# A change to a kernel

A Trainium2 kernel in raw Bass. Each change is traced through the code before it is run; then its result is given, and at the end why.

## The inputs

From the reference program:

~~~python
D_MODEL = 1024
BATCH = 1
SEQ = 1024
DEPTH = 1
N_MIXERS = 3
PLE_DIM = 256
EPS = 1e-6
ATTN_HEADS = 16
ATTN_KV_HEADS = 4
ATTN_HEAD_DIM = 64
WINDOW = 128
ATTN_BLOCK = 128
CONV_WIDTH = 31
SSM_EXPAND = 2
SSM_D_INNER = SSM_EXPAND * D_MODEL
SSM_HEAD_DIM = 64
SSM_HEADS = SSM_D_INNER // SSM_HEAD_DIM
SSM_GROUPS = 8
SSM_STATE = 128
SSM_CONV = 4
SSM_CHUNK = 128
MLP_HIDDEN = 4 * D_MODEL
kernel_name = "hybrid_swa_conformer_ssd_trunk"
~~~

The reference program's inputs, by name, type and shape:

~~~text
x: float32 [1, 1024, 1024]
p: float32 [1, 1, 1024, 256]
mix_norm_g: float32 [1, 1024]
mlp_norm_g: float32 [1, 1024]
ple_norm_g: float32 [1, 1024]
a_wqkv: float32 [1, 1024, 1536]
a_q_norm_g: float32 [1, 64]
a_k_norm_g: float32 [1, 64]
a_sinks: float32 [1, 16]
a_wo: float32 [1, 1024, 1024]
b_w_pw1: float32 [0, 1024, 2048]
b_b_pw1: float32 [0, 2048]
b_w_dw: float32 [0, 31, 1024]
b_b_dw: float32 [0, 1024]
b_ln_g: float32 [0, 1024]
b_ln_b: float32 [0, 1024]
b_w_pw2: float32 [0, 1024, 1024]
b_b_pw2: float32 [0, 1024]
c_w_in: float32 [0, 1024, 6176]
c_w_conv: float32 [0, 4, 4096]
c_b_conv: float32 [0, 4096]
c_dt_bias: float32 [0, 32]
c_A_log: float32 [0, 32]
c_D: float32 [0, 32]
c_norm_g: float32 [0, 2048]
c_w_out: float32 [0, 2048, 1024]
m_w1: float32 [1, 1024, 4096]
m_w2: float32 [1, 4096, 1024]
ple_w_proj: float32 [1, 256, 1024]
ple_w_gate: float32 [1, 1024, 1024]
~~~

## The kernel

This version passes the check below. Parts that the changes do not touch are left out, as marked.

~~~python
from contextlib import ExitStack
import concourse.bass as bass
from concourse import mybir
F32 = mybir.dt.float32
F32R = mybir.dt.float32r
ALU = mybir.AluOpType
ACT = mybir.ActivationFunctionType
AX = mybir.AxisListType
P = 128
BANK = 512
EPS = 1e-6
WO_DVE, WO_POOL = (0, 2, 4, 6), (1, 3, 5, 7)
WARM_UP = 34
HI, LO = 0, 1
PASSES = ((HI, HI), (HI, LO), (LO, HI))
MASKED = -1e30
Q8_HEAD, Q8_TAIL = range(0, 6), range(6, 8)
# ... lines 18 to 24 stand in the diff
            ("z22", (1, 0), (0, 0), ALU.subtract, ((0, 0, ALU.add), (1, 0, ALU.add))),
            ("m1", (0, 0), (1, 1), ALU.add, ((0, 0, ALU.add), (1, 1, ALU.add))),
            ("m6", (0, 0), (0, 1), ALU.add, ((1, 1, ALU.add),)),
            ("m7", (1, 0), (1, 1), ALU.add, ((0, 0, ALU.add),)))
RAW2_WB = (6, 7, 4, 5, 0, 1, 2, 3)
SPILLED = ("z11", "z22", "m1", "m2", "m5", "m6", "m7")
def trunk_layer(nc, x, p, mix_g, mlp_g, ple_g, wqkv, gq, gk, sinks, wo, w1, w2, w_proj, w_gate, out):
    T, D = x.shape
    HD = gq.shape[0]
    H = sinks.shape[0]
    QKV = wqkv.shape[1]
    KV = (QKV // HD - H) // 2
    G = H // KV
    NB = T // P
    KT = D // P
    NG = w1.shape[1] // BANK
    MT = BANK // P
    PT = p.shape[1] // P
    NC = D // BANK
    GROUPS = KV
    assert (KT, NB, G, KV, HD, NG, PT, NC) == (8, 8, 4, 4, 64, 8, 2, 2)
    U_W1 = 12
# ... lines 47 to 56 left out
    with ExitStack() as ctx:
# ... lines 58 to 63 left out
        WA_f = sb("WA_f", [P, 4, 2, 4, BANK], F32, first_wa)
# ... lines 65 to 69 left out
        wo_raw = sb("wo_raw", [P, KT, D], F32)
        RES = sb("RES", [P, NB, D], F32)
# ... lines 72 to 74 left out
        ring = sb("ring", [P, 2, D], F32)
        gain = sb("gain", [P, D], F32)
# ... lines 77 to 108 left out
        xn = sb("xn", [P, D], F32, in_a)
        xb = sb("xb", [P, D], F32, in_a)
# ... lines 111 to 116 left out
        hn = sb("hn", [P, D], F32, in_b)
        only_b = ExitStack()
        xr = sb("xr", [P, D], F32, only_b)
        sb("gap", [P, P // 2], F32, only_b)
        oT = sb("oT", [P, 2, 2, BANK], F32R, only_b)
        only_b.close()
        emb = sb("emb", [P, NB, PT * P], F32, in_b)
        act_buf = sb("act_buf", [P, 2, BANK], F32, in_b)
        in_b.close()
        sig = act_buf
        heads = {"k": kn[:], "q0": qn[:, 0:H // 2 * HD], "q8": qn[:, H // 2 * HD:H * HD]}
        wq_q = WA[:].rearrange("p (s k n) -> p s k n", s=2, k=KT)
        wq_kv = WB[:].rearrange("p (s k n) -> p s k n", s=2, k=KT)
        wo_s = WA[:].rearrange("p (s k n) -> p s k n", s=2, k=KT)
        w1_s = WB[:].rearrange("p (s k n) -> p s k n", s=2, k=KT)
        w2_s = WA[:, 0:8192].rearrange("p (s k n) -> p s k n", s=2, k=MT)
        hid = WA[:, 8192:16384].rearrange("p (s k n) -> p s k n", s=2, k=MT)
        g1_s = WA[:, 0:8192].rearrange("p (s k n) -> p s k n", s=2, k=KT)
        wp_s = WA[:, 8192:12288].rearrange("p (s k n) -> p s k n", s=2, k=PT)
        eT = WA[:, 12288:16384].rearrange("p (s k n) -> p s k n", s=2, k=PT)
        pair = [ctx.enter_context(nc.psum_tensor(f"pair{i}", [P, 2, BANK], F32)) for i in range(4)]
        ps = [pair[i // 2][:, i % 2, :] for i in range(8)]
        a_slot = (slot_ring[:], oT[:].rearrange("p a s n -> p (a s n)").rearrange("p (s k n) -> p s k n", s=2, k=4),
# ... lines 140 to 146 stand in the diff
                 "m1": RES[:, 7, :], "m2": hn[:], "m5": gain[:]}
        z_buf["m6"], z_buf["m7"] = z_buf["z12"], z_buf["z21"]
        def halves(z):
            return z.rearrange("p (m n) -> p m n", m=2)
        def z_of(i):
            th, m = i // MT, i % MT
            return halves(z_buf[f"z{m // 2 + 1}{th + 1}"])[:, m % 2, :]
        def raw_w1(g, h):
            if g % 2 == 1:
                return RES[:, 2 * h:2 * h + 2, :].rearrange("p b (k n) -> p (b k) n", n=BANK)
            return uT_f[:, h, 0:4, BANK:2 * BANK]
        def w1_quadrant(g, khalf, hhalf):
            return raw_w1(g, khalf)[:, :, hhalf * 2 * P:(hhalf + 1) * 2 * P]
# ... lines 160 to 176 stand in the diff
                 act_buf[:].rearrange("p a n -> p (a n)"), hn[:]]
        R2 = len(raw2)
        def landed(n):
            return 16 * (n // R2 + 1) + (16 if n % R2 < len(RAW2_WB) else 0)
        def row_kept(b):
            return 16 * ((U_W1 - b + 7) // 8 + 1)
        units = []
        unit_of = {}
        for t in range(STEPS):
            for what in range(2 if PRODUCTS[t // LAST][2] is None else 3):
                unit_of[t, what] = len(units)
                units.append((t, what))
        sums_of = [t for t in range(STEPS) if PRODUCTS[t // LAST][2] is not None]
        def joined(t):
            return sums_of.index(t) + 1
        def operand(t, which, s):
            k0, n0 = ((0, 1), (0, 0), (1, 1), (1, 0))[t % 4]
            return uT[:, s, 4 * k0 + 2 * which:4 * k0 + 2 * which + 2, n0 * BANK:(n0 + 1) * BANK]
        def unit(t, what):
            return raw2[unit_of[t, what] % R2].rearrange("p (k n) -> p k n", k=2)
        posts = [(j, m, i) for j in range(len(PRODUCTS)) for m in range(4) for i in range(len(PRODUCTS[j][4]))]
# ... lines 198 to 211 left out
        row_moved = [sem(f"row_moved{i}") for i in range(8)]
# ... lines 213 to 264 left out
        wo_half = sem("wo_half")
# ... lines 266 to 270 left out
        hn_ready = sem("hn_ready")
        uT_done = sem("uT_done")
        uT_hi = sem("uT_hi")
        uT_ready = sem("uT_ready")
        z_ready = sem("z_ready")
# ... lines 276 to 281 left out
        z12_part = sem("z12_part")
# ... lines 283 to 286 left out
        a_ready = sem("a_ready")
        prod_done = sem("prod_done")
        z_copied = sem("z_copied")
        z_added = sem("z_added")
        z_clipped = sem("z_clipped")
        zq_ready = sem("zq_ready")
        m_ready = {m: sem(f"{m}_ready") for m in ("m1", "m2", "m5", "m6", "m7")}
# ... lines 294 to 313 left out
        h_kept = nc.dram_tensor("h_kept", [NB, P, D], F32, kind="Internal").ap()
        hid_kept = nc.dram_tensor("hid_kept", [len(SPILLED), LAST, P, D], F32, kind="Internal").ap()
# ... lines 316 to 323 left out
        def split_to(kind, k, s):
            return {"kv": lambda: wq_kv[:, s, 2 * k:2 * k + 2, :],
                    "q0": lambda: wq_q[:, s, 2 * k:2 * k + 2, 0:BANK],
                    "q8": lambda: wq_q[:, s, 2 * k:2 * k + 2, BANK:D],
# ... lines 328 to 338 left out
        def q_heads(X, odd):
            at = 0 if X == "q0" else H // 2
            return slice(at + odd, at + H // 2, 2)
# ... lines 342 to 346 left out
        def _(sp):
# ... lines 348 to 351 left out
            for u in range(U_W1):
# ... lines 353 to 361 left out
                sp.dma_start(RES[:, u % 8, :].rearrange("p (k n) -> p k n", k=2),
                             rows_of(wqkv, u % 4, col, BANK)).then_inc(row_moved[u % 8], 16)
# ... lines 364 to 366 left out
            sp.dma_start(gain[:], mlp_g.partition_broadcast(P)).then_inc(gain_in, 16)
# ... lines 368 to 384 left out
            def spill_h(b):
                sp.wait_ge(h_added, 2 * b + 2)
                sp.dma_start(h_kept[b], RES[:, b, :]).then_inc(row_moved[b], 16)
# ... lines 388 to 392 left out
            def load_w1(g):
                for h in range(2):
                    sp.dma_start(raw_w1(g, h), w1[4 * h * P:4 * (h + 1) * P, g * BANK:(g + 1) * BANK]
                                 .rearrange("(k p) n -> p k n", p=P)).then_inc(w1_in[g % 2], 16)
            def spill(z, g):
                sp.dma_start(hid_kept[SPILLED.index(z), g], z_buf[z]).then_inc(spilled[z], 16)
            sp.wait_ge(hn_ready, 4)
            for b in range(4):
                sp.wait_ge(row_moved[b], row_kept(b))
            load_w1(1)
            sp.wait_ge(z_squared, 2)
            spill("z11", 0)
            sp.wait_ge(z_squared, 8)
            spill("z22", 0)
            sp.wait_ge(z_ready, 8)
            sp.wait_ge(t_sum, 1)
            load_w1(2)
            for m in ("m5", "m1", "m2", "m6", "m7"):
                sp.wait_ge(m_ready[m], 1)
                spill(m, 0)
            for g in range(1, LAST):
# ... lines 414 to 420 stand in the diff
                sp.wait_ge(zq_ready, 4 * (g - 1) + 3)
                spill("z11", g)
                for m in ("m1", "m6", "m5", "m7"):
                    sp.wait_ge(m_ready[m], g + 1)
                    spill(m, g)
            def load_w2(k):
                if k < 2:
                    sp.wait_ge(prod_done, NP)
                else:
                    sp.wait_ge(w_split, U_W2 + k - 1)
                sp.dma_start(ring[:, k % 2, :], w2[LAST * BANK + k * P:LAST * BANK + (k + 1) * P, :]).then_inc(ring_in[k % 2], 16)
            def load_unit(n):
                t, what = units[n]
                left, first, second, how, places = PRODUCTS[t // LAST]
                g = t % LAST
                if n < R2:
                    s, v = ((a_ready, N1), (a_ready, N1), (a_ready, NP - 2), (a_ready, NP - 2), (prod_done, NP - 2),
                            (prod_done, NP - 2), (prod_done, NP - 1), (prod_done, NP - 1), (hid_ready, 1),
                            (prod_done, NP - 3), (prod_done, NP - 3), (spilled["m2"], 16 * LAST))[n]
                    sp.wait_ge(s, v)
                else:
# ... lines 442 to 446 left out
                if what == 0:
                    sp.wait_ge(spilled[left], 16 * (g + 1))
                    src = hid_kept[SPILLED.index(left), g].rearrange("p (k n) -> p k n", k=2)
                else:
                    r, c = first if what == 1 else second
                    at = g * BANK + r * 2 * P
                    src = w2[at:at + 2 * P, c * BANK:(c + 1) * BANK].rearrange("(k p) n -> p k n", p=P)
                sp.dma_start(unit(t, what), src).then_inc(raw2_in[n % R2], 16)
            for n in range(len(units)):
# ... lines 456 to 459 left out
                if units[n] == (7, 1):
                    sp.wait_ge(hid_ready, 4)
                    sp.wait_ge(spilled["m1"], 16 * LAST)
                    sp.wait_ge(spilled["m6"], 16 * LAST)
                    sp.wait_ge(spilled["m7"], 16 * LAST)
                    for b in (4, 5, 6, 7, 0, 1, 2, 3):
                        sp.dma_start(RES[:, b, :], h_kept[b]).then_inc(h_back, 16)
                    sp.wait_ge(spilled["m5"], 16 * LAST)
                    sp.dma_start(gain[:], ple_g.partition_broadcast(P)).then_inc(gain_in, 16)
# ... lines 469 to 484 left out
            for s in range(NB * NC):
                c, b = s // NB, s % NB
                sp.wait_ge(out_ready, s + 1)
                sp.dma_start(out[b * P:(b + 1) * P, c * BANK:(c + 1) * BANK],
                             RES[:, b, c * BANK:(c + 1) * BANK]).then_inc(out_done, 16)
            sp.wait_ge(out_done, 16 * NB * NC)
        @block.gpsimd
        def _(pool):
# ... lines 493 to 498 left out
            def row_norm(squares, var_sem, rstd_sem, b):
                stand(pool, squares, b + 1)
                pool.tensor_scalar(row_var[:], row_ssq[:], 1.0 / D, EPS, ALU.mult, ALU.add).then_inc(var_sem, 1)
# ... lines 502 to 539 left out
            def wo_lo_unit(k):
                pool.wait_ge(wo_hi, k + 1)
                pool.tensor_tensor(wo_s[:, LO, k, :], wo_raw[:, k, :], wo_s[:, HI, k, :].bitcast(F32),
# ... lines 543 to 597 left out
        def _(act):
            def hi_unit(u, kind, k, free=()):
                for s, v in free:
                    wait(act, s, v)
                if isinstance(u, int) and u < U_W1:
                    act.wait_ge(row_moved[u % 8], 16 * (u // 8 + 1))
                    raw = RES[:, u % 8, :]
# ... lines 605 to 607 left out
                dst = split_to(kind, k, HI)
                nc.scalar.activation(dst, shaped(raw, dst), ACT.Copy).then_inc(w_hi, 1)
            def wo_hi_unit(k):
                act.wait_ge(projected["q8"], NB)
                act.wait_ge(wb_in[k], 16)
                nc.scalar.activation(wo_s[:, HI, k, :], wo_raw[:, k, :], ACT.Copy).then_inc(wo_hi, 1)
# ... lines 614 to 617 left out
            def xT_hi_half(b, hf):
                act.wait_ge(xT_done, 2 * b + (1 + hf))
                wait(act, projected["q8"], b)
                nc.scalar.activation(xT[:, HI, 4 * hf:4 * hf + 4, :], tr_bank[hf][:].rearrange("p (k n) -> p k n", k=4),
# ... lines 622 to 643 left out
            def v_hi_part(b):
# ... lines 645 to 648 left out
                nc.scalar.activation(values(1, HI), vnext[:].rearrange("p (v d) -> p v d", v=KV),
                                     ACT.Copy).then_inc(v_hi, 1)
            def k_hi_part(b):
# ... lines 652 to 655 left out
                nc.scalar.activation(kT[:, HI, :, 1, :], ps[6][:].rearrange("p (a n) -> p a n", a=KV),
                                     ACT.Copy, scale=gk_col[:]).then_inc(T_hi["k"], 1)
            def q_hi_part(X, b, odd):
                act.wait_ge(turned[X], b + 1)
                wait(act, scores_ready, 8 * b + (-4 if X == "q0" else 0))
                rows = q_rows(odd, HI)
# ... lines 662 to 672 left out
            def pT_hi_part(t):
                for kt in range(2):
                    act.wait_ge(probs_turned, 2 * t + (1 + kt))
                    wait(act, pv_done, t)
                    nc.scalar.activation(pT[:, HI, kt, :], pT_bank[kt][:], ACT.Copy).then_inc(pT_hi, 1)
            def attention_out(n, j):
# ... lines 679 to 681 left out
                dst = RES[:].rearrange("p b n -> p (b n)")[:, bass.ds(n * D + j * 2 * P, 2 * P)]
# ... lines 683 to 726 left out
            def oT_hi_half(b, hf):
# ... lines 728 to 732 left out
                wait(act, wo_half, 2 * b + (hf - 1))
                src = RES[:].rearrange("p b n -> p (b n)")[:, bass.ds(b * D + hf * BANK, BANK)]
                nc.scalar.activation(oT[:, hf, HI, :], src, ACT.Copy).then_inc(oT_hi, 1)
            act.dma_start(gain[:], mix_g.partition_broadcast(P)).then_inc(gain_in, 16)
# ... lines 737 to 772 left out
            def h_squares(b, summed_sem, base, bb):
                act.wait_ge(attended, NB * GROUPS)
                wait(act, uT_done, 2 * bb)
                stand(act, summed_sem, base + 2 * b + 2)
                src = RES[:].rearrange("p b n -> p (b n)")[:, bass.ds(b * D, D)]
                nc.scalar.activation(hn[:], src, ACT.Square, accum_out=row_ssq[:]).then_inc(h_squared, 1)
            def uT_hi_part(b, bb, banks):
                for hf in range(2):
                    act.wait_ge(pv_done, NB * GROUPS)
                    act.wait_ge(uT_done, 2 * bb + (hf + 1))
                    nc.scalar.activation(uT[:, HI, 4 * hf:4 * hf + 4, bass.ds(b * P, P)],
# ... lines 784 to 787 left out
                    oT_hi_half(b + 1, 0)
                    oT_hi_half(b + 1, 1)
                uT_hi_part(b - 2, b - 2, b_banks(odd))
                h_squares(b - 1, h_added, 0, b - 1)
            h_squares(0, h_added, 0, 0)
            for k in range(2):
                hi_unit(U_W1 + k, "w1", k, [(wo_lo, len(WO_DVE)), (wo_lo_pool, len(WO_POOL))])
            step(2, False)
            with act.Fori(0, (NB - 4) // 2) as i:
                step(2 * i + 3, True)
                step(2 * i + 4, False)
            for k in range(2, 4):
                hi_unit(U_W1 + k, "w1", k)
            step(NB - 1, True, last=True)
            def relu(i):
                act.wait_ge(z_ready, i + 1)
                act.wait_ge(h_added, 2 * NB)
                if i // 2 in (1, 2, 3):
                    b = i // 2 + 3
                    act.wait_ge(row_moved[b], row_kept(b))
                    act.wait_ge(hn_ready, b + 1)
# ... lines 809 to 814 stand in the diff
                if i in (0, 5, 6):
                    act.wait_ge(w1_in[g % 2], 32 * ((g + 1) // 2))
                else:
                    act.wait_ge(a_sum, summed_by(g, i))
                if q == 0:
                    act.wait_ge(w_split, U_W2)
                elif q == 1:
                    act.wait_ge(wo_half, 2 * NB)
                elif q < 4:
                    act.wait_ge(z_ready, 8)
                else:
                    act.wait_ge(prod_done, q - 3)
                nc.scalar.activation(a_slot[q % 4][:, HI], a_source(g, i), ACT.Copy).then_inc(a_hi, 1)
            def take(q):
                g, i = group_of(q)
                if i not in (0, 1, 2, 6):
                    return
                act.wait_ge(prod_done, q + 1)
                y, z = pair[2 if g % 2 == 1 else 3], pair[0]
                if i == 0:
                    act.wait_ge(m_ready["m1"], g)
                    act.wait_ge(m_ready["m5"], g)
                    act.wait_ge(m_ready["m6"], g)
                    act.wait_ge(spilled["z11"], 16 * g)
                    nc.scalar.activation(halves(z_buf["z11"]), y[:], ACT.Copy).then_inc(z_copied, 1)
                if i == 1:
                    act.wait_ge(m_ready["m7"], g)
                    act.wait_ge(spilled["z22"], 16 * g)
                    nc.scalar.activation(halves(z_buf["z22"]), z[:], ACT.Copy).then_inc(z_copied, 1)
                if i == 2:
                    act.wait_ge(spilled["m6"], 16 * g)
                    nc.scalar.activation(halves(z_buf["z12"]), y[:], ACT.Copy).then_inc(z_copied, 1)
                if i == 6:
                    act.wait_ge(spilled["m7"], 16 * g)
                    nc.scalar.activation(halves(z_buf["z21"]), y[:], ACT.Relu).then_inc(z_clipped, 1)
            def op_hi_part(t):
                for which in range(2):
# ... lines 852 to 855 left out
                        act.wait_ge(raw2_in[n % R2], landed(n))
                    if t < 4:
                        act.wait_ge(*((a_ready, N1 * (LAST - 1)), (prod_done, NP - 6), (prod_done, NP - 3),
                                      (prod_done, NP - 1))[t])
                    else:
                        act.wait_ge(step_done, t - 3)
                    nc.scalar.activation(operand(t, which, HI), unit(t, which), ACT.Copy).then_inc(op_hi, 1)
            for i in range(2 * MT):
                if i == 0:
                    act.wait_ge(wo_half, 2 * NB)
                relu(i)
                if i == 0:
                    uT_hi_part(NB - 2, NB - 2, b_banks(False))
                    h_squares(NB - 1, h_added, 0, NB - 1)
                if i == 1:
                    uT_hi_part(NB - 1, NB - 1, b_banks(True))
                if i == 4:
                    t_hi_part(T1)
                if i == 5:
                    t_hi_part(T2)
                if i == 6:
# ... lines 877 to 890 stand in the diff
                    op_hi_part(q - NP + 2)
            take(NP - 1)
            def z_hi_part(n):
                act.wait_ge(prod_done, NP)
                act.wait_ge(zq_ready, 4 * LAST)
                h, th = n % 2, n // 2
                nc.scalar.activation(hid[:, HI, 2 * h:2 * h + 2, th * BANK:(th + 1) * BANK],
                                     halves(z_buf[f"z{h + 1}{th + 1}"]), ACT.Copy).then_inc(hid_hi, 1)
            for t in range(STEPS):
                if t + 2 < STEPS:
                    op_hi_part(t + 2)
                if t < 4:
                    z_hi_part(t)
                elif t < 8:
                    hi_unit(U_W2 + t - 4, "w2", t - 4)
            def uT_hi_part_d(b):
                uT_hi_part(b, NB + b, d_banks(b % 2))
            for a in range(NB):
                if a % 2 == 0:
                    hi_unit(U_GATE0 + a // 2, "w1", a // 2, [(op_ready, 2 * STEPS)])
                if a >= 1:
# ... lines 912 to 922 left out
            for q in range(4):
                act.wait_ge(emb_turned, q + 1)
                act.wait_ge(w2_done, 2 * NB)
                nc.scalar.activation(eT[:, HI, q // 2, (q % 2) * BANK:(q % 2 + 1) * BANK], ps[q][:],
# ... lines 927 to 934 left out
        def _(dve):
            def lo_unit(u, kind, k):
                raw = RES[:, u % 8, :] if isinstance(u, int) and u < U_W1 else ring[:, k % 2, :]
                dst, top = split_to(kind, k, LO), split_to(kind, k, HI)
                dve.wait_ge(w_hi, u + 1)
                nc.vector.tensor_tensor(dst, shaped(raw, dst), top.bitcast(F32), ALU.subtract).then_inc(w_split, 1)
            def x_norm(b):
                dve.wait_ge(x_rstd, b + 1)
                nc.vector.scalar_tensor_tensor(out=xn[:], in0=xb[:], scalar=row_rstd[:], in1=gain[:],
                                               op0=ALU.mult, op1=ALU.mult).then_inc(xn_ready, 1)
            def xT_lo_half(b, hf):
                dve.wait_ge(xT_hi, 2 * b + (1 + hf))
                nc.vector.tensor_tensor(xT[:, LO, 4 * hf:4 * hf + 4, :], tr_bank[hf][:].rearrange("p (k n) -> p k n", k=4),
                                        xT[:, HI, 4 * hf:4 * hf + 4, :].bitcast(F32),
# ... lines 949 to 972 left out
            def k_lo_part(b):
                dve.wait_ge(T_hi["k"], b + 1)
                nc.vector.scalar_tensor_tensor(
                    out=kT[:, LO, :, 1, :], in0=ps[6][:].rearrange("p (a n) -> p a n", a=KV),
                    scalar=gk_col[:], in1=kT[:, HI, :, 1, :].bitcast(F32), op0=ALU.mult,
                    op1=ALU.subtract).then_inc(T_ready["k"], 1)
            def q_lo_part(X, b, odd):
                high, low = q_rows(odd, HI), q_rows(odd, LO)
# ... lines 981 to 985 left out
            def v_lo_part(b):
# ... lines 987 to 989 left out
                nc.vector.tensor_tensor(values(LO), vnext[:].rearrange("p (v d) -> p v d", v=KV),
                                        values(HI).bitcast(F32), ALU.subtract).then_inc(v_ready, 1)
# ... lines 992 to 1020 left out
            def pT_lo_part(t):
                for kt in range(2):
                    dve.wait_ge(pT_hi, 2 * t + (1 + kt))
                    nc.vector.tensor_tensor(pT[:, LO, kt, :], pT_bank[kt][:], pT[:, HI, kt, :].bitcast(F32),
# ... lines 1025 to 1068 left out
            flat = RES[:].rearrange("p b n -> p (b n)")
            def wo_lo_unit(k):
                dve.wait_ge(wo_hi, k + 1)
                nc.vector.tensor_tensor(wo_s[:, LO, k, :], wo_raw[:, k, :], wo_s[:, HI, k, :].bitcast(F32),
                                        ALU.subtract).then_inc(wo_lo, 1)
            def oT_lo_half(b, hf):
                dve.wait_ge(oT_hi, 2 * b + (hf + 1))
                nc.vector.tensor_tensor(oT[:, hf, LO, :], flat[:, bass.ds(b * D + hf * BANK, BANK)],
                                        oT[:, hf, HI, :].bitcast(F32), ALU.subtract).then_inc(oT_ready, 1)
# ... lines 1078 to 1111 left out
            def add_attention(b, odd):
                dve.wait_ge(wo_half, 2 * b + 2)
                dve.wait_ge(xr_in, 16 * b + 16)
                dve.wait_ge(oT_ready, 2 * b + 2)
                for c in range(NC):
                    nc.vector.tensor_tensor(flat[:, bass.ds(b * D + c * BANK, BANK)], ps[2 * odd + c][:],
                                            xr[:, c * BANK:(c + 1) * BANK], ALU.add).then_inc(h_added, 1)
            def h_norm(b, bb, gains):
                dve.wait_ge(gain_in, 16 * gains)
                dve.wait_ge(h_rstd, bb + 1)
                nc.vector.scalar_tensor_tensor(out=hn[:], in0=flat[:, bass.ds(b * D, D)], scalar=row_rstd[:],
                                               in1=gain[:], op0=ALU.mult, op1=ALU.mult).then_inc(hn_ready, 1)
            def uT_lo_part(b, bb, banks):
                for hf in range(2):
                    dve.wait_ge(uT_hi, 2 * bb + (hf + 1))
                    nc.vector.tensor_tensor(uT[:, LO, 4 * hf:4 * hf + 4, bass.ds(b * P, P)],
                                            banks[hf][:].rearrange("p (k n) -> p k n", k=4),
                                            uT[:, HI, 4 * hf:4 * hf + 4, bass.ds(b * P, P)].bitcast(F32),
# ... lines 1130 to 1156 left out
            def t1_first():
                dve.wait_ge(wo_half, 2 * NB)
                dve.wait_ge(uT_ready, 2 * NB)
                nc.vector.tensor_tensor(tsum[T1], u(HI, 0, 1), u(HI, 0, 0), ALU.subtract).then_inc(t_step, 1)
# ... lines 1161 to 1166 left out
            def t2_first():
                dve.wait_ge(t_sum, 1)
                nc.vector.tensor_tensor(tsum[T2], u(HI, 1, 1), tsum[T1], ALU.subtract).then_inc(t_step, 1)
            def t2_second():
                dve.wait_ge(t_step, 3)
                nc.vector.tensor_tensor(tsum[T2], tsum[T2], u(LO, 1, 1), ALU.add).then_inc(t_sum, 1)
            def t3_first():
                dve.wait_ge(t_sum, 2)
                nc.vector.tensor_tensor(tsum[T3], tsum[T2], u(HI, 0, 0), ALU.subtract).then_inc(t_step, 1)
            def t3_second():
                dve.wait_ge(t_step, 5)
                nc.vector.tensor_tensor(tsum[T3], tsum[T3], u(LO, 0, 0), ALU.subtract).then_inc(t_sum, 1)
            def t4_first():
                dve.wait_ge(t_sum, 2)
                nc.vector.tensor_tensor(tsum[T4], u(HI, 1, 0), tsum[T2], ALU.subtract).then_inc(t_step, 1)
            def t4_second():
                dve.wait_ge(t_step, 5)
                nc.vector.tensor_tensor(tsum[T4], tsum[T4], u(LO, 1, 0), ALU.add).then_inc(t_sum, 1)
            def t_lo_part(j):
                dve.wait_ge(t_hi, j + 1)
                nc.vector.tensor_tensor(t_s[:, j, LO], tsum[j], t_s[:, j, HI].bitcast(F32),
                                        ALU.subtract).then_inc(t_ready, 1)
            def a_sum_part(g, i):
                if i not in (1, 2, 3, 4):
                    return
# ... lines 1192 to 1199 stand in the diff
                    add = nc.vector.tensor_tensor(dst, a_source(g, 1), w1_quadrant(g, 0, 0), ALU.subtract)
                if i == 3:
# ... lines 1202 to 1218 stand in the diff
                dve.wait_ge(a_hi, q + 1)
                nc.vector.tensor_tensor(a_slot[q % 4][:, LO], a_source(g, i), a_slot[q % 4][:, HI].bitcast(F32),
                                        ALU.subtract).then_inc(a_ready, 1)
            def join_chains(q):
                g, i = group_of(q)
                name, place = joined_after(q)
                if name is None:
                    return
                dve.wait_ge(prod_done, q + 1)
                y, z, x = pair[2 if g % 2 == 1 else 3], pair[0], pair[1]
                buf = halves(z_buf[name])
                if name == "z21":
# ... lines 1231 to 1241 stand in the diff
                name, place = joined_after(q)
                if name in (None, "z21"):
                    return
                dve.wait_ge(z_added, 3 * (g - 1) + place)
                buf = z_buf[name]
                nc.vector.scalar_tensor_tensor(out=buf, in0=buf, scalar=0.0, in1=buf, op0=ALU.max,
                                               op1=ALU.mult).then_inc(zq_ready, 1)
            def sum_quadrants(m, g):
                x, y, op = {"m1": ("z11", "z22", ALU.add), "m2": ("z12", "z22", ALU.add),
                            "m5": ("z11", "z21", ALU.add), "m6": ("z12", "z11", ALU.subtract),
                            "m7": ("z21", "z22", ALU.subtract)}[m]
# ... lines 1253 to 1263 stand in the diff
                    return
                for what in (1, 2):
                    n = unit_of[t, what]
                    dve.wait_ge(raw2_in[n % R2], landed(n))
                nc.vector.tensor_tensor(unit(t, 1), unit(t, 1), unit(t, 2), PRODUCTS[t // LAST][3]).then_inc(b_joined, 1)
            def op_lo_part(t):
                for which in range(2):
                    dve.wait_ge(op_hi, 2 * t + which + 1)
# ... lines 1272 to 1277 stand in the diff
                    h_norm(NB - 1, NB - 1, 2)
                if i == 1:
                    uT_lo_part(NB - 1, NB - 1, b_banks(True))
                if i == 2:
                    t1_first()
                    t1_second()
                if i == 3:
                    t1_third()
                    t2_first()
                if i == 4:
                    t2_second()
                    t_lo_part(T1)
                if i == 5:
                    early_sums()
# ... lines 1292 to 1327 stand in the diff
                if place == 6 and g < LAST:
                    sum_quadrants("m2", g)
                if place == 0 and q > 0:
                    sum_quadrants("m5", g - 1)
                if place == 1 and q > N1:
                    sum_quadrants("m7", g - 1)
                if q >= NP - 3:
                    join_w2(q - NP + 3)
            join_chains(NP - 1)
            def z_lo_part(n):
                h, th = n % 2, n // 2
                dst, top = (hid[:, s, 2 * h:2 * h + 2, th * BANK:(th + 1) * BANK] for s in (LO, HI))
                dve.wait_ge(hid_hi, n + 1)
                nc.vector.tensor_tensor(dst, halves(z_buf[f"z{h + 1}{th + 1}"]), top.bitcast(F32),
                                        ALU.subtract).then_inc(hid_ready, 1)
            def post(n):
                b, c, op = post_tile(n)
                dve.wait_ge(step_done, (posts[n][0] + 1) * LAST)
                earlier = [x for x in range(n) if post_tile(x)[0:2] == (b, c)]
                if earlier:
                    dve.wait_ge(posted, earlier[-1] + 1)
# ... lines 1349 to 1352 left out
                nc.vector.tensor_tensor(RES[:, b, cols], RES[:, b, cols], bank[:], op).then_inc(posted, 1)
# ... lines 1354 to 1367 left out
            def add_group(b, c):
# ... lines 1369 to 1372 left out
                nc.vector.tensor_tensor(RES[:, b, cols], ps[4 + a % 4][:], RES[:, b, cols],
# ... lines 1374 to 1382 left out
            def add_gated(s):
# ... lines 1384 to 1390 left out
                nc.vector.tensor_tensor(RES[:, b, cols], RES[:, b, cols], sig[:, s % 2, :],
                                        ALU.add).then_inc(out_ready, 1)
            uT_lo_part(NB - 1, 2 * NB - 1, d_banks(True))
            for q in range(4):
                cols = slice((q % 2) * BANK, (q % 2 + 1) * BANK)
                dve.wait_ge(eT_hi, q + 1)
                nc.vector.tensor_tensor(eT[:, LO, q // 2, cols], ps[q][:], eT[:, HI, q // 2, cols].bitcast(F32),
# ... lines 1398 to 1407 left out
        def _(pe):
# ... lines 1409 to 1418 left out
            def project(X, b, first_block=False, kts=range(KT)):
# ... lines 1420 to 1424 left out
                w, at = {"k": (wq_kv, 0), "q0": (wq_q, 0), "q8": (wq_q, BANK)}[X]
                for kt in kts:
                    if first_block and kt % 2 == 0:
                        pe.wait_ge(w_split, 4 * PARTS.index(X) + kt // 2 + 1)
                    for i, (s, m) in enumerate(PASSES):
                        mm = nc.tensor.matmul(proj_bank[X][:], xT[:, s, kt, :], w[:, m, kt, at:at + BANK],
# ... lines 1431 to 1452 left out
            def scores(n, j):
# ... lines 1454 to 1457 left out
                for r in range(G):
                    dst = score_bank[r // 2][:, (r % 2) * 2 * P:(r % 2 + 1) * 2 * P]
                    for m in (HI, LO):
                        mm = nc.tensor.matmul(dst, qT[:, G * j + r, :], kT[:, m, j, :, :].rearrange("p a n -> p (a n)"),
                                              start=(m == HI), stop=(m == LO))
# ... lines 1463 to 1473 left out
            def weigh_values(n, j):
# ... lines 1475 to 1479 left out
                for kt in range(2):
                    for s, m in PASSES:
                        for odd in range(2):
                            at = 2 * HD * j + (0 if odd else HD)
                            mm = nc.tensor.matmul(pv_bank[:, 0:2 * P], vz[:, kt, s, at:at + 2 * HD],
# ... lines 1485 to 1516 left out
            def project_out(b, odd, ks=range(KT)):
# ... lines 1518 to 1523 left out
                for k in ks:
# ... lines 1525 to 1527 left out
                    if isinstance(b, int) and b == 0:
                        if k in WO_DVE:
                            pe.wait_ge(wo_lo, WO_DVE.index(k) + 1)
                        else:
                            pe.wait_ge(wo_lo_pool, WO_POOL.index(k) + 1)
# ... lines 1533 to 1537 left out
                    if k % 4 == 3:
                        mm.then_inc(wo_half, 1)
# ... lines 1540 to 1564 left out
            def turn_h(b, bb, banks):
                pe.wait_ge(hn_ready, bb + 1)
# ... lines 1567 to 1570 left out
                for hf in range(2):
                    for k in range(4):
                        kt = 4 * hf + k
                        mm = nc.tensor.transpose(banks[hf][:, k * P:(k + 1) * P], hn[:, kt * P:(kt + 1) * P], ident[:])
                    mm.then_inc(uT_done, 1)
# ... lines 1576 to 1583 left out
            for i in range(2 * MT):
# ... lines 1585 to 1592 left out
                    pe.wait_ge(uT_ready, 2 * NB)
                wait(pe, z_squared, i - 3)
                for kt in range(KT):
                    for q, (s, r) in enumerate(PASSES):
                        mm = nc.tensor.matmul(ps[i % 4][:], w1_s[:, s, kt, m * P:(m + 1) * P],
                                              uT[:, r, kt, th * BANK:(th + 1) * BANK],
                                              start=(kt == 0 and q == 0), stop=(kt == KT - 1 and q == 2))
                mm.then_inc(z_ready, 1)
                if i == 0:
                    turn_h(NB - 2, NB - 2, b_banks(False))
                if i == 1:
                    turn_h(NB - 1, NB - 1, b_banks(True))
            def right(i):
                return {0: lambda s: u_quadrant(s, 0, 0), 1: lambda s: t_s[:, T1, s], 2: lambda s: t_s[:, T2, s],
                        3: lambda s: u_quadrant(s, 1, 1), 4: lambda s: t_s[:, T3, s],
                        5: lambda s: u_quadrant(s, 1, 0), 6: lambda s: t_s[:, T4, s]}[i]
            def product(q):
                g, i = group_of(q)
                pe.wait_ge(a_ready, q + 1)
                if g == 1 and i in (1, 2, 4, 6):
                    pe.wait_ge(t_ready, {1: 1, 2: 2, 4: 3, 6: 4}[i])
                if i == 0:
# ... lines 1615 to 1632 stand in the diff
                    for k in range(4):
                        for n, (s, r) in enumerate(PASSES):
                            mm = nc.tensor.matmul(chain[:, m, :], a_slot[q % 4][:, s, k, m * P:(m + 1) * P],
                                                  right(i)(r)[:, k, :], start=(opens and k == 0 and n == 0),
                                                  stop=(closes and k == 3 and n == 2), skip_group_check=True)
                mm.then_inc(prod_done, 1)
            for q in range(NP):
                product(q)
            def contract(t):
                j, g = t // LAST, t % LAST
                pe.wait_ge(op_ready, 2 * t + 2)
                if g == 0 and j < 2:
                    pe.wait_ge(z_added, 3 * LAST)
                    pe.wait_ge(zq_ready, 4 * LAST if j == 1 else 4 * (LAST - 1))
                if g == 0 and j >= 2:
                    pe.wait_ge(posted, posts_until(j - 2))
                for m in range(4):
                    for k in range(2):
                        for n, (s, r) in enumerate(PASSES):
                            mm = nc.tensor.matmul(ps[4 * (j % 2) + m][:], operand(t, 0, s)[:, k, m * P:(m + 1) * P],
                                                  operand(t, 1, r)[:, k, :], start=(g == 0 and k == 0 and n == 0),
                                                  stop=(g == LAST - 1 and k == 1 and n == 2), skip_group_check=True)
# ... lines 1655 to 1738 left out
~~~

## The check

Each version is built for the chip and then run in the instruction-level simulator with its race detector on. The run must end, and the outputs must be finite and agree with the reference within bounds. A version can fail by a data race, a semaphore race, a deadlock, NaN or inf, wrong values, a read of memory that it has not written, or a refusal by the build. The simulator fills memory that was never written with NaN and refuses most reads of bytes that still belong to an earlier tile.

## Change 1, to the kernel above

~~~diff
--- before.py
+++ after.py
@@ -18,7 +18,7 @@
 PARTS = ("k", "q0", "q8")
 N1 = 7
 T1, T2, T3, T4 = range(4)
-FIRST_ORDER = (0, 5, 3, 1, 2, 4, 6)
+FIRST_ORDER = (0, 3, 2, 1, 4, 5, 6)
 PRODUCTS = (("m2", (0, 0), None, None, ((1, 0, ALU.add), (1, 1, ALU.subtract))),
             ("m5", (1, 1), None, None, ((0, 0, ALU.subtract), (0, 1, ALU.add))),
             ("z11", (0, 1), (1, 1), ALU.subtract, ((0, 1, ALU.add), (1, 1, ALU.add))),
@@ -140,7 +140,8 @@
                   WB[:, 0:2048].rearrange("p (s k n) -> p s k n", s=2, k=4),
                   WB[:, 2048:4096].rearrange("p (s k n) -> p s k n", s=2, k=4))
         sum_a, sum_b, sum_c = (wo_raw[:, k, :].rearrange("p (k n) -> p k n", k=4) for k in (4, 5, 6))
-        early_s1, early_s2, early_s4 = (z.rearrange("p (k n) -> p k n", k=4) for z in (hn[:], gain[:], RES[:, 7, :]))
+        early_s1, early_s2, early_s4 = (WA_f[:, j, HI].rearrange("p k n -> p (k n)")[:, at:at + D]
+                                        .rearrange("p (k n) -> p k n", k=4) for j, at in ((3, 0), (3, D), (2, 0)))
         tsum = [WA_f[:, j, LO] for j in range(4)]
         t_s = WA[:].rearrange("p (j s k n) -> p j s k n", j=4, s=2, k=4)
         z_buf = {"z11": xr[:], "z21": RES[:, 4, :], "z12": RES[:, 5, :], "z22": RES[:, 6, :],
@@ -160,17 +161,20 @@
         def u_quadrant(s, khalf, thalf):
             return uT[:, s, 4 * khalf:4 * khalf + 4, thalf * BANK:(thalf + 1) * BANK]
         def a_source(g, i):
-            sums = (sum_a, sum_b, early_s4, sum_c) if g == 1 else (sum_a, sum_b, sum_a, sum_b)
+            sums = (early_s1, early_s2, early_s4, sum_c) if g == 1 else (sum_a, sum_b, sum_a, sum_b)
             return {0: lambda: w1_quadrant(g, 0, 0), 1: lambda: sums[0], 2: lambda: sums[1], 3: lambda: sums[2],
                     4: lambda: sums[3], 5: lambda: w1_quadrant(g, 1, 0), 6: lambda: w1_quadrant(g, 1, 1)}[i]()
         def group_of(q):
             return q // N1 + 1, FIRST_ORDER[q] if q < N1 else q % N1
         def summed_by(g, i):
-            return {3: 3, 1: 4, 2: 5, 4: 6}[i] if g == 1 else 4 * (g - 1) + i + 2
+            return 4 * (g - 1) + i
+        def copied_by(g, name):
+            order = ("z11", "z12", "z22") if g == 1 else ("z11", "z22", "z12")
+            return 3 * (g - 1) + order.index(name) + 1
         def joined_after(q):
             g, i = group_of(q)
-            if g == 1:
-                return {5: ("z11", 1), 2: ("z12", 2), 4: ("z22", 3), 6: ("z21", 4)}.get(i, (None, 0))
+            if g == 1 and i in (1, 3):
+                return ("z12", 1) if i == 1 else (None, 0)
             return {3: ("z12", 1), 4: ("z22", 2), 5: ("z11", 3), 6: ("z21", 4)}.get(i, (None, 0))
         raw2 = [wo_raw[:, k, :] for k in RAW2_WB]
         raw2 += [emb[:].rearrange("p b n -> p (b n)")[:, 0:D], emb[:].rearrange("p b n -> p (b n)")[:, D:2 * D],
@@ -414,7 +418,7 @@
                 if g + 2 <= LAST:
                     sp.wait_ge(a_ready, N1 * g)
                     load_w1(g + 2)
-                sp.wait_ge(zq_ready, 4 * (g - 1) + (3 if g == 1 else 2))
+                sp.wait_ge(zq_ready, 4 * (g - 1) + 2)
                 spill("z22", g)
                 sp.wait_ge(m_ready["m2"], g + 1)
                 spill("m2", g)
@@ -809,6 +813,8 @@
                 nc.scalar.activation(z_of(i), ps[i % 4][:], ACT.Relu).then_inc(z_relu, 1)
             def t_hi_part(j):
                 act.wait_ge(t_sum, j + 1)
+                if j in (T3, T4):
+                    act.wait_ge(a_ready, 2 if j == T3 else 4)
                 nc.scalar.activation(t_s[:, j, HI], tsum[j], ACT.Copy).then_inc(t_hi, 1)
             def a_hi_part(q):
                 g, i = group_of(q)
@@ -877,14 +883,14 @@
                     a_hi_part(0)
                     a_hi_part(1)
             for q in range(NP):
+                if q == 2:
+                    t_hi_part(T3)
                 if q < N1:
                     a_hi_part(q + 2)
                 if q > 0:
                     take(q - 1)
                 if N1 <= q < NP - 2:
                     a_hi_part(q + 2)
-                if q == 2:
-                    t_hi_part(T3)
                 if q == 3:
                     t_hi_part(T4)
                 if q >= NP - 2:
@@ -1192,8 +1198,6 @@
                 dst = a_source(g, i)
                 if i == 1:
                     dve.wait_ge(w1_in[g % 2], 32 * ((g + 1) // 2))
-                    if g == 1:
-                        dve.wait_ge(z_ready, 8)
                     add = nc.vector.tensor_tensor(dst, w1_quadrant(g, 0, 1), w1_quadrant(g, 1, 1), ALU.add)
                 if i == 2:
                     dve.wait_ge(a_sum, summed_by(g, 1))
@@ -1202,17 +1206,17 @@
                     dve.wait_ge(a_sum, summed_by(g, 2))
                     add = nc.vector.tensor_tensor(dst, w1_quadrant(g, 1, 0), a_source(g, 2), ALU.subtract)
                 if i == 4:
+                    if g == 1:
+                        dve.wait_ge(z_ready, 8)
                     add = nc.vector.tensor_tensor(dst, w1_quadrant(g, 0, 0), w1_quadrant(g, 0, 1), ALU.subtract)
                 add.then_inc(a_sum, 1)
             def early_sums():
                 dve.wait_ge(w1_in[1], 32)
-                dve.wait_ge(uT_done, 2 * NB)
+                dve.wait_ge(wo_half, 2 * NB)
                 nc.vector.tensor_tensor(early_s1, w1_quadrant(1, 0, 1), w1_quadrant(1, 1, 1), ALU.add).then_inc(a_sum, 1)
                 dve.wait_ge(a_sum, 1)
-                dve.wait_ge(hn_ready, NB)
                 nc.vector.tensor_tensor(early_s2, early_s1, w1_quadrant(1, 0, 0), ALU.subtract).then_inc(a_sum, 1)
                 dve.wait_ge(a_sum, 2)
-                dve.wait_ge(row_moved[7], row_kept(7))
                 nc.vector.tensor_tensor(early_s4, w1_quadrant(1, 1, 0), early_s2, ALU.subtract).then_inc(a_sum, 1)
             def a_lo_part(q):
                 g, i = group_of(q)
@@ -1231,11 +1235,12 @@
                     dve.wait_ge(z_clipped, g)
                     nc.vector.tensor_tensor(buf, y[:], buf, ALU.mult).then_inc(zq_ready, 1)
                     return
-                dve.wait_ge(z_copied, 3 * (g - 1) + {"z11": 1, "z22": 2, "z12": 3}[name])
+                dve.wait_ge(z_copied, copied_by(g, name))
                 chain = {"z12": z, "z22": y, "z11": x}[name]
                 if g == 1 and name == "z12":
                     nc.vector.tensor_tensor(buf, pair[3][:], buf, ALU.add).then_inc(z12_part, 1)
                     dve.wait_ge(z12_part, 1)
+                    dve.wait_ge(z_copied, copied_by(1, "z22"))
                 nc.vector.tensor_tensor(buf, chain[:], buf, ALU.add).then_inc(z_added, 1)
             def square_joined(q):
                 g, i = group_of(q)
@@ -1253,11 +1258,15 @@
                 if g == 0:
                     dve.wait_ge(z_squared, 8)
                 else:
-                    dve.wait_ge(zq_ready, 4 * (g - 1) + {"m2": 3 if g == 1 else 2, "m1": 3, "m6": 3, "m5": 4, "m7": 4}[m])
+                    dve.wait_ge(zq_ready, 4 * (g - 1) + {"m2": 2, "m1": 3, "m6": 3, "m5": 4, "m7": 4}[m])
                     if m in ("m1", "m2", "m5"):
                         dve.wait_ge(spilled[m], 16 * g)
                 if g == 0 and m == "m1":
-                    dve.wait_ge(a_ready, 3)
+                    dve.wait_ge(row_moved[7], row_kept(7))
+                if g == 0 and m == "m2":
+                    dve.wait_ge(uT_done, 2 * NB)
+                if g == 0 and m == "m5":
+                    dve.wait_ge(hn_ready, NB)
                 nc.vector.tensor_tensor(z_buf[m], z_buf[x], z_buf[y], op).then_inc(m_ready[m], 1)
             def join_w2(t):
                 if PRODUCTS[t // LAST][2] is None:
@@ -1272,6 +1281,10 @@
                     nc.vector.tensor_tensor(operand(t, which, LO), unit(t, which), operand(t, which, HI).bitcast(F32),
                                             ALU.subtract).then_inc(op_ready, 1)
             for i in range(2 * MT):
+                if i == 6:
+                    t4_first()
+                if i == 7:
+                    t3_first()
                 square(i)
                 if i == 0:
                     uT_lo_part(NB - 2, NB - 2, b_banks(False))
@@ -1292,36 +1305,37 @@
                 if i == 6:
                     a_lo_part(0)
                     a_lo_part(1)
-                    t4_first()
                 if i == 7:
-                    t3_first()
                     t_lo_part(T2)
             for q in range(NP):
                 g, place = q // N1 + 1, q % N1
-                if q > 0:
+                if q > 0 and q != 4:
                     join_chains(q - 1)
+                if q == 2:
+                    t_lo_part(T3)
+                if q == 5:
+                    t_lo_part(T4)
                 if q + 2 < NP:
                     a_lo_part(q + 2)
+                if q == 4:
+                    join_chains(3)
                 if q >= NP - 2:
                     op_lo_part(q - NP + 2)
                 if q == 0:
-                    a_sum_part(1, 1)
-                    a_sum_part(1, 2)
                     for m in ("m5", "m1", "m2", "m6"):
                         sum_quadrants(m, 0)
                 if q == 1:
                     t3_second()
-                    t4_second()
                     a_sum_part(1, 4)
-                if q == 2:
-                    t_lo_part(T3)
                     sum_quadrants("m7", 0)
                 if q == 3:
-                    t_lo_part(T4)
+                    t4_second()
                 if place == 0 and q > 0:
                     sum_quadrants("m1", g - 1)
                     sum_quadrants("m6", g - 1)
-                if q > 0:
+                if q == 5:
+                    square_joined(3)
+                if q > 0 and q != 4:
                     square_joined(q - 1)
                 if N1 <= q + 3 < NP:
                     a_sum_part(*group_of(q + 3))
@@ -1615,18 +1629,18 @@
                     if g == 1:
                         pe.wait_ge(uT_ready, 2 * NB)
                     if g == 2:
-                        pe.wait_ge(z_added, 2)
+                        pe.wait_ge(z_added, 1)
                     wait(pe, zq_ready, 4 * (g - 2))
                 if i in (1, 5) and g == 1:
                     pe.wait_ge(z_squared, 8)
                 if i == 1:
                     wait(pe, z_added, 3 * (g - 2) + (2 if g == 2 else 1))
                 if i in (2, 4) or (i == 3 and g > 1):
-                    pe.wait_ge(z_copied, 3 * (g - 1) + i - 1)
+                    pe.wait_ge(z_copied, copied_by(g, {2: "z11", 3: "z22", 4: "z12"}[i]))
                 if i == 5:
                     wait(pe, z_added, 3 * (g - 2) + 3)
                 if i == 6:
-                    pe.wait_ge(z_added, 3 * (g - 1) + (3 if g == 1 else 2))
+                    pe.wait_ge(z_added, 3 * (g - 1) + 2)
                 chain = {1: pair[0], 3: pair[3] if g == 1 else pair[0], 5: pair[1]}.get(i, pair[2 if g % 2 == 1 else 3])
                 opens, closes = i in (0, 1, 5) or (g == 1 and i == 3), i in (3, 5, 6) or (g == 1 and i == 1)
                 for m in range(2):
~~~

### Trace

1. Hunks in order.
- FIRST_ORDER: products q=0..6 of group 1 become i=0,3,2,1,4,5,6.
- early_s1, early_s2, early_s4 move from hn, gain, RES[:,7] into WA_f[:,3,HI] (columns 0:1024 and 1024:2048) and WA_f[:,2,HI] (0:1024), the places of t_s[:,T4,HI] and t_s[:,T3,HI].
- a_source, summed_by, copied_by, joined_after: new sources, and new a_sum, z_copied, z_added, zq_ready counts.
- SP: spill of z22 waits zq_ready 2.
- ACT: t_hi_part(T3/T4) waits a_ready 2/4; T3 moves to the top of q==2.
- DVE: a_sum_part and early_sums waits; join_chains waits; guards moved into sum_quadrants; t4_first, t3_first, t4_second, t_lo_part, join_chains(3), square_joined(3) reordered.
- PE: z_added and z_copied counts for pair[0..3].

2. a_sum. early_sums gives 1, 2, 3; a_sum_part(1,4) at q==1 gives 4. summed_by(1,i)=i matches, and summed_by(2,1)=5 follows at q=5 (group_of(8)). ACT a_hi_part(4) (i=4) is issued at q=2 and waits a_sum 4, which DVE reaches at q=1 after t3_second. No count is short.

3. Does ACT overwrite an early sum before it is read? early_s4 (i=3, product 1) is read by a_hi_part(1) and a_lo_part(1); `act.wait_ge(a_ready, 2 ...)` precedes the T3 write. early_s2 is product 2 (a_ready 3) and early_s1 product 3 (a_ready 4); the T4 write waits a_ready 4. DVE reads of s1 and s2 inside early_sums finished before a_sum 3, which a_hi_part(1) waits for. The first writes land on wo_s bytes, behind `dve.wait_ge(wo_half, 2 * NB)`. All three are written under WA_f at i==5, before any read.

4. Deadlock in the new order? DVE before the loop: t1 gives t_step 1, 2; t2_first 3; t4_first 4 (i==6); t3_first 5 (i==7). t3_second at q=1 (t_sum 3), t4_second at q=3 (t_sum 4), so T3 stays third. ACT q=2: T3 waits t_sum 3 and a_ready 2; DVE q=2 t_lo_part(T3) waits t_hi 3, then a_lo_part(4) waits a_hi 5 from ACT q=2. ACT q=3: a_hi_part(5) waits prod_done 2, take(2) waits prod_done 3, T4 waits t_sum 4 from DVE q=3, which needs only a_hi 6. DVE q=4: a_lo_part(6) needs a_hi 7 (ACT q=4, prod_done 3); join_chains(3) needs z_copied 3 from take(3), also ACT q=4. take(3) waits m_ready["m7"] 1 (DVE q=1) and spilled["z22"] 16. t_ready 3 (q=2) precedes product 4, t_ready 4 (q=5) precedes product 6. No cycle appears.

5. Group 1 counts. Copies: take(0) z11 =1, take(2) z12 =2, take(3) z22 =3, as copied_by(1). Joins: z12 after q=3 (z_added 1), z22 after q=4 (2), z11 after q=5 (3). Squares: at q=5 square_joined(3) gives zq 1, square_joined(4) zq 2; q=6 z11 zq 3; q=7 z21 zq 4. m2 needs z12, z22 (2); m1, m6 need 3; m5, m7 need 4. The z22 spill at zq 2 is correct.

6. PSUM. Product 2 adds onto pair[2] after z_copied 1; product 4 after copied_by(1,"z12")=2; product 6 after z_added 2, the z22 join that reads pair[2]. pair[0] is read by ACT in take(3) and by DVE in the z12 join; `dve.wait_ge(z_copied, copied_by(1, "z22"))` serialises the two, which matters since the Trainium skill, PSUM — Partial Sum Buffer, states that reads by two engines of one bank and quadrant collide. Product 7 (g=2, i=0) reopens pair[3] after z_added 1, issued behind z12_part. Product 8 reopens pair[0] after z_added 2. These close.

7. Moved guards. m1 into RES[:,7] now waits row_moved[7], m2 into hn waits uT_done 16 (an earlier bound than any later use), m5 into gain waits hn_ready 8. Each guard went with its buffer.

8. The removed wait: a_sum_part lost `if g == 1: dve.wait_ge(z_ready, 8)` at i==1 and gained it at i==4. sum_c is wo_raw[:,6], a raw2 entry in RAW2_WB, so it aliases WB, which holds w1_s. The write of sum_c is behind z_ready 8. sum_a and sum_b are first written at q=5, after it on DVE with completed waits between.

9. t3_first and t4_first, moved ahead of square(i). They write tsum[T3] = WA_f[:,2,LO], tsum[T4] = WA_f[:,3,LO], behind t1_first's wo_half 16, and read tsum[T2] after t_sum 2. Neighbours on DVE: t4_first at the top of i==6 follows early_sums, whose last instruction writes WA_f[:,2,HI] 0:1024 and reads WA_f[:,3,HI]; the bytes are disjoint from [:,3,LO]. t3_first reads uT HI, written long before and covered by uT_ready 16.

10. Is the read of tsum[T2] by t_lo_part(T2) affected? It reads `tsum[T2]` and overwrites it in place as `t_s[:, T2, LO]`, on DVE behind t4_first and t3_first in the old order and the new. t3_second waits t_step 5 and t4_second waits t_step 5, both covering 4 and 5.

11. Who overwrites uT columns? load_w1(2) writes `uT_f[:, h, 0:4, BANK:2 * BANK]`, i.e. u(s,0,1), after z_ready 8 and t_sum 1. t3, t4 read u(0,0), u(1,0); products read (0,0), (1,1), (1,0). Untouched.

12. load_w1(3) into RES[:,0:4] waits a_ready N1*1=7. DVE readers of group 1 quadrants: early_sums, a_sum_part(1,4) at q=1, a_lo_part up to 6. ACT waited a_sum 4 before a_hi 5, and a_ready 7 follows. Closed by that chain.

13. a_slot. a_hi_part(1) has i=3: waits a_sum 3 and wo_half 16 for oT bytes. a_hi_part(2), (3) write WB after z_ready 8. a_hi_part(0), (1) come at ACT i==6; DVE early_sums at i==5 needs only w1_in[1] 32. Later slots wait prod_done q-3.

14. Reordered join at q=4 and z buffers. take(2) writes z12 (RES[:,5]) after spilled["m6"] 16; m6 aliases z12 and is formed at q=0, spilled fourth after m5, m1, m2, all from q=0. m2 reads z12 before m6 overwrites it in place on DVE, an order the change keeps. take(3) writes z22 after m7 (last reader; m1, m2 earlier, m1 waited in take(0)). m7 overwrites z21, read by m5 at q=0. SP reaches spill m7 after m_ready m7, from q=1; take(6) waits for it.

15. PE start on pair[3] in product 1 (i=3, g=1, opens): it waits only a_ready 2. ps[6], ps[7] users in b_banks are left out; uT_lo_part(NB-1) precedes a_lo_part(1) on DVE and product 0 waited uT_ready 16. Product 3 on pair[0] and product 5 on pair[1] wait z_squared 8. Product 1 has closes true and product 3 opens and closes, independent of order.

16. Build legality. WA_f is the F32 name; the early sums are written and read as F32 there, and t_s later writes those bytes as F32R through WA, the pattern tsum already has in the LO halves. The rearranges are contiguous, 2048 columns per (j,s). The sums are never matmul operands. No space is added.

17. Weighing. Counts agree, no cycle is found, and each reused buffer has a wait. The riskiest new access is the T4 write into WA_f[:,3,HI] over early_s1 and early_s2, closed by `act.wait_ge(a_ready, 2 if j == T3 else 4)`; next is the double read of pair[0], closed by the copied_by(1,"z22") wait. The forecast is a pass.

Verdict before the run: it passes the check (chance of passing: 72 in 100).

### Result

The version passed the check.

## Why change 1 passed

A near version failed with a data race:

~~~text
PsumBankConflict: PSUM bank conflict (core 0): DVE READ(pair0) and the earlier Activation READ(pair0) both use PSUM bank 0, partitions 0-31, and nothing orders them: the earlier instruction is Activation instruction #416 and engine DVE is only synchronized with Activation instructions through #415.
Prior Instruction I-1726 : ACT Activation wait:S[z22_spilled]>=16 out=[dt.float32@RES_set+6144:[[8192, 128], [1, 1024]]] in=[dt.float32@pair0_set:[[1024, 128], [1, 1024]], 0, 1, 0] func=ActivationFunctionType.Copy  update:S[z_copied]++1
[cut]
~~~

From that version to this one:

~~~diff
--- before.py
+++ after.py
@@ -1241,4 +1241,5 @@
                     nc.vector.tensor_tensor(buf, pair[3][:], buf, ALU.add).then_inc(z12_part, 1)
                     dve.wait_ge(z12_part, 1)
+                    dve.wait_ge(z_copied, copied_by(1, "z22"))
                 nc.vector.tensor_tensor(buf, chain[:], buf, ALU.add).then_inc(z_added, 1)
             def square_joined(q):
~~~

The new `FIRST_ORDER` puts i=2 at q=2, ahead of i=1 at q=3, and `joined_after` ties the `z12` join to i=1, so the product in `pair[0]` (`{1: pair[0], ...}`) now has two readers released by the same count, `prod_done` 4. ACT's `take(3)` copies it into `z_buf["z22"]`, and DVE's `join_chains(3)` adds it into `z12`. The first `z_copied` wait of that join, `copied_by(1, "z12")` = 2, covers the copies only through `take(2)`. The line `dve.wait_ge(z_copied, copied_by(1, "z22"))`, value 3, holds the DVE read until the ACT read completes.

The near version lacks exactly that line. Its message names I-1726, an ACT Copy from `pair0_set` to `RES_set+6144` (6 × 1024, `RES[:, 6, :]`, z22) that waits `z22_spilled` 16 and raises `z_copied`: the copy in `take(3)`. The message is cut before the DVE instruction. The reader is the `z12` join: it is the read of `pair[0]` directly behind the added line, and the next join, `join_chains(4)`, already waits for `z_copied` 3.

The deciding rule is in the message and in the Trainium skill, PSUM — Partial Sum Buffer: two engines on one bank and quadrant collide even when both read, raising an error and returning wrong data on trn2.

Before the change the order protected this pair: i=1 came before i=2, the z22 copy was count 2, and the join waited for 3. The simulator pass settles nothing about the chip; a chip run is not run.

The trace in hindsight. The forecast was right. Step 6 decided it: both readers of `pair[0]` and the closing wait.

Step 8 is false for `sum_b` in "first written at q=5": `a_sum_part(*group_of(q + 3))` has i=0 at q=4 and writes nothing, writes `sum_a` at q=5 (i=1) and `sum_b` at q=6 (i=2). Step 13 is false in "needs only w1_in[1] 32": `early_sums` also has `dve.wait_ge(wo_half, 2 * NB)`, which `t1_first` has already passed at i==2. Neither slip changes the conclusion of its step.

Step 8 (WB alias), step 15 (`b_banks`) and step 16 (`WA_f` against `WA`) rested on left-out lines; the pass settles them for the simulator.

To carry over. When a reordering of matmul products changes which semaphore count a PSUM evacuation carries, list every ScalarE and VectorE reader of each bank and check that a wait orders each pair, read against read included.
